# A change to a kernel

A Trainium2 kernel in Tile for eight cores. Each change is traced through the code before it is run; then its result is given, and at the end why.

## The inputs

From the reference program:

~~~python
D_MODEL = 1024
BATCH = 1
SEQ = 1024
DEPTH = 1
PLE_DIM = 256
CONV_HEADS = 8
CONV_HEAD_DIM = 64
CONV_WIDTH = CONV_HEADS * CONV_HEAD_DIM
CONV_K = 3
MLA_HEADS = 8
Q_LORA = 256
KV_LORA = 128
QK_NOPE = 64
QK_ROPE = 32
V_HEAD = 64
MLA_WIDTH = MLA_HEADS * V_HEAD
D_MIX = CONV_WIDTH + MLA_WIDTH
D_IN = 3 * CONV_WIDTH + Q_LORA + KV_LORA + QK_ROPE
D_FF = 2816
FFN_CONV_K = 3
Q_BLOCK = 128
ROPE_THETA = 10000.0
EPS = 1e-6
kernel_name = "hybrid_shortconv_mla_convffn_ple"
_first_inputs = setup_float32
_narrow_inputs = setup_float32
~~~

The reference program's inputs, by name, type and shape, before any split over the cores:

~~~text
x: bfloat16 [1, 1024, 1024]
p: bfloat16 [1, 1, 1024, 256]
norm_mix_g: bfloat16 [1, 1024]
w_in: bfloat16 [1, 1024, 1952]
conv_w: bfloat16 [1, 3, 512]
q_norm_g: bfloat16 [1, 256]
w_uq: bfloat16 [1, 256, 768]
kv_norm_g: bfloat16 [1, 128]
w_ukv: bfloat16 [1, 128, 1024]
w_o: bfloat16 [1, 1024, 1024]
norm_ffn_g: bfloat16 [1, 1024]
w_up: bfloat16 [1, 1024, 5632]
ffn_conv_w: bfloat16 [1, 3, 5632]
ffn_conv_b: bfloat16 [1, 5632]
w_down: bfloat16 [1, 2816, 1024]
ple_norm_g: bfloat16 [1, 1024]
w_ple_gate: bfloat16 [1, 1024, 1024]
w_ple_proj: bfloat16 [1, 256, 1024]
final_norm_g: bfloat16 [1024]
~~~

## The kernel

This version passes the check below. Parts that the changes do not touch are left out, as marked.

~~~python
import ml_dtypes
import numpy as np
import concourse.bass as bass
import concourse.tile as tile
from concourse import mybir
from concourse.libnrt import CoreAddress, get_dma_mask_from_physical, logical_to_physical_core_id
BF = mybir.dt.bfloat16
F32 = mybir.dt.float32
ALU = mybir.AluOpType
ACTF = mybir.ActivationFunctionType
AX = mybir.AxisListType
G8 = [list(range(8))]
D = 1024
T = 128
NH = 8
EPS = 1e-6
DFF = 2816
PW = DFF // 4
FW = 384
def input_shard_spec():
    sh = ("core_a", "core_b", "hbm")
    return {"p": (None, None, sh, None)}
def kernel(tc, ins, outs):
# ... lines 24 to 26 left out
    E = mybir.EngineType
# ... lines 28 to 32 left out
    cos, sin = np.cos(ang), np.sin(ang)
    tbl = np.concatenate([cos, cos, -sin, sin], axis=1).astype(np.float32)
    tbl_d = nc.inline_tensor(tbl, name="ropetbl")
    hm = np.ones((8, 128, 2), dtype=np.float32)
    hm[0, :, 0] = 0.0
    hm[7, :, 1] = 0.0
# ... lines 39 to 47 left out
    with ExitStack() as es:
# ... lines 49 to 51 left out
        def after(i, j):
            tc.add_manual_dep(i.ins, j.ins.name, mybir.DependencyInfo(mybir.DependencyClass.Sync, mybir.DependencyReason.DATA),
                              reason="keep the DMA engines free for the exchange")
        nc.scalar.preload_act_table_set("natural_log_exp_and_others")
        wlat = wts.tile([128, 8, 416], BF, name="wlat")
        nc.scalar.dma_start(out=wlat[:, 0:2, :], in_=w_in[:, 0:2, 1536:1952])
        X = act.tile([128, D], BF, name="X")
        nc.sync.dma_start(out=X[:], in_=x[0, bass.ds(pid * T, T), :])
        ident = cst.tile([128, 128], BF, name="ident")
# ... lines 61 to 63 left out
        rows = cst.tile([8, 128], BF, name="rows")
        nc.scalar.dma_start(out=rows[0:8, :], in_=ins["norm_mix_g"][0].rearrange("(a b) -> a b", b=128))
        tb = cst.tile([128, 64], F32, name="tb")
        nc.sync.dma_start(out=tb[:], in_=tbl_d[bass.ds(pid * T, T), :])
        rows1 = cst.tile([16, 128], BF, name="rows1")
# ... lines 69 to 71 left out
        wukv = wts.tile([128, 1024], BF, name="wukv")
        nc.sync.dma_start(out=wukv[:], in_=ins["w_ukv"][0])
        wuq = wts.tile([128, 2, 768], BF, name="wuq")
        nc.sync.dma_start(out=wuq[:], in_=ins["w_uq"][0].rearrange("(kt k) n -> k kt n", k=128))
        hmk = cst.tile([128, 2], F32, name="hmk")
        late = []
        def big(nm):
            return wts.tile([128, 2048], BF, tag="big", bufs=16, name=nm)
        rows2 = cst.tile([16, 128], BF, name="rows2")
        frow = cst.tile([4, 2 * FW], BF, name="frow")
        emk = cst.tile([128, 2], F32, name="emk")
        P_t = act.tile([128, 256], BF, name="P_t")
# ... lines 84 to 92 left out
        def small():
            if smalls:
                o, i_ = smalls.pop(0)
                late.append(nc.sync.dma_start(out=o, in_=i_))
        wcv = []
        for jh in range(2):
            vs = [None] * 3
            for i in (0, 2, 1):
# ... lines 101 to 103 left out
                if jh == 0 and i == 0:
                    XH = act.tile([2, D], BF, name="XH", tag="fct", bufs=4)
                    nc.sync.dma_start(out=XH[0:1, :], in_=x[0, bass.ds((pid * T + 1023) % 1024, 1), :])
                    nc.sync.dma_start(out=XH[1:2, :], in_=x[0, bass.ds((pid * T + 128) % 1024, 1), :])
                    nc.sync.dma_start(out=hmk[:], in_=hm_d[bass.ds(pid, 1), :, :].rearrange("o a b -> (o a) b"))
                if jh == 0 and i == 2:
                    wcv02 = dm
# ... lines 111 to 125 left out
        wup = wts.tile([128, 8, 2 * FW], BF, name="wup")
# ... lines 127 to 129 left out
        wpp = wts.tile([128, 2, D], BF, name="wpp")
# ... lines 131 to 134 left out
        def w_gate(a, b):
            for i in range(a, b):
                v = big(f"wg{i}")[:].rearrange("k (kt n) -> k kt n", kt=2)
                (late, late, late5, late5)[i].append(nc.sync.dma_start(out=v, in_=w_gt[:, i * 2:(i + 1) * 2, :]))
                wg.extend([v[:, 0, :], v[:, 1, :]])
        w_gate(0, 2)
        gfin = wts.tile([128, D], BF, name="gfin")
        late.append(nc.sync.dma_start(out=gfin[:], in_=ins["final_norm_g"].rearrange("(o n) -> o n", o=1).broadcast_to([128, D])))
        wd = []
        w_down = ins["w_down"][0].rearrange("(p q) n -> q p n", q=PW)
# ... lines 145 to 167 left out
        mhalf = cst.tile([128, 2], F32, name="mhalf")
        nc.gpsimd.memset(mhalf[:], -0.5)
        def rstd_of(ms, n=128, nm="", add=None):
            r = act.tile([n, 1], F32, name="rstd" + nm)
            if add is not None:
                me = act.tile([n, 1], F32, name="mse" + nm)
                nc.gpsimd.tensor_scalar(out=me[:], in0=ms, scalar1=add, scalar2=None, op0=ALU.add)
                ms = me[:]
            nc.gpsimd.tensor_tensor(out=r[:], in0=ms, in1=mhalf[0:n, 0:1], op=ALU.pow)
            return r
        def rstd_act(ms, add, nm):
            r = act.tile([128, 1], F32, name="rstd" + nm)
            if add is None:
                nc.scalar.activation(r[:], ms, ACTF.Ln)
            else:
                nc.scalar.activation(r[:], ms, ACTF.Ln, bias=add)
            nc.scalar.activation(r[:], r[:], ACTF.Exp, scale=-0.5)
            return r
        junk = act.tile([128, D], BF, name="junk")
        KH = [(0, 2), (2, 4), (4, 8)]
        kTh = [act.tile([98, 8, b - a, T], BF, name=f"kT{a}") for a, b in KH]
        kOf = [(i, h - a) for i, (a, b) in enumerate(KH) for h in range(a, b)]
        vA = act.tile([128, 8, 520], BF, name="vA")
        qT = act.tile([98, 8, T], BF, name="qT")
        yT = act.tile([128, 8, T], BF, name="yT")
        x2 = act.tile([128, D], F32, name="x2")
        wtmp = cst.tile([128, 1], F32, name="wtmp")
        pj = act.tile([128, D], F32, name="pj")
        ALL = {E.PE, E.DVE, E.Activation}
        SC = 96.0 ** -0.5
        zz = act.tile([128, 512], BF, name="zz", tag="pt", bufs=4)
        nc.gpsimd.memset(zz[:], 0.0)
        ones = act.tile([128, 128], F32, name="ones")
        nc.gpsimd.memset(ones[:], 1.0)
        kO = act.tile([98, 8, T], BF, name="kO", tag="kO")
        nc.gpsimd.memset(kO[96:98, :, :], 1.0)
        vO = act.tile([128, 8, 65], BF, name="vO")
        nc.gpsimd.memset(vO[:, :, 64:65], 1.0)
        kvs = ExitStack()
        cc = kvs.enter_context(tc.collective(replica_groups=G8, shared_outs=[k[:] for k in kTh] + [vA[:]], sems=4))
        wu8 = wukv[:].rearrange("l (h c) -> l h c", h=8)
        wq8 = wuq[:].rearrange("l k (h c) -> l k h c", h=8)
        with tc.psum_pool(name="ps1", bufs=1) as ps, tc.manual_schedule(engines=ALL | {E.Pool}):
            def tpose(dst, src, n=128):
                nc.tensor.transpose(dst, src, ident[0:n, 0:n])
            gv = cst.tile([128, 40], F32, name="gv")
            fcw = cst.tile([128, 6, 4], F32, name="fcw")
            vp = ps.tile([128, 40], BF, name="vp", tag="tp", bufs=2)
            lp = ps.tile([128, 512], F32, name="mm", bufs=5)
            k4 = ps.tile([96, 4, 128], F32, name="k4")
            def spin(n, w=390):
                for _ in range(n):
                    nc.tensor.matmul(k4[:].rearrange("a b c -> a (b c)")[:, 0:w], zz[:, 0:96], zz[:, 0:w], start=True, stop=True)
            spin(6)
            tpose(vp[:, 0:8], rows[0:8, :], 8)
            hT = act.tile([128, 8, 128], BF, name="hT", tag="H")
            hTn = act.tile([128, 8, 130], BF, name="hTn")
            hpA = ps.tile([128, 5, 128], BF, name="tp", bufs=2)
            hpB = ps.tile([128, 3, 128], BF, name="tp", bufs=2)
            ms = act.tile([128, 2], F32, name="ms")
            nc.vector.tensor_tensor_reduce(out=junk[:, 0:512], in0=X[:, 0:512], in1=X[:, 0:512], scale=1.0 / D, scalar=EPS,
                                           op0=ALU.mult, op1=ALU.add, accum_out=ms[:, 0:1])
            nc.scalar.activation(junk[:, 512:1024], X[:, 512:1024], ACTF.Square, scale=float(D) ** -0.5, accum_out=ms[:, 1:2])
            nc.scalar.copy(gv[:, 0:8], vp[:, 0:8])
            msx = act.tile([128, 1], F32, name="msx")
            nc.gpsimd.tensor_tensor(out=msx[:], in0=ms[:, 0:1], in1=ms[:, 1:2], op=ALU.add)
            rs = rstd_of(msx[:], nm="x")
            emx = act.tile([128, 1], F32, name="emx")
            nc.gpsimd.tensor_scalar(out=emx[:], in0=msx[:], scalar1=EPS, scalar2=None, op0=ALU.mult)
            for kt in range(8):
                tpose((hpA[:, kt, :] if kt < 5 else hpB[:, kt - 5, :]), X[:, kt * 128:(kt + 1) * 128])
            for a, b in ((0, 3), (3, 5)):
                nc.vector.tensor_tensor(out=hT[:, a:b, :], in0=hpA[:, a:b, :],
                                        in1=gv[:, a:b].unsqueeze(2).broadcast_to([128, b - a, 128]), op=ALU.mult)
            for kt in range(5, 8):
                nc.scalar.activation(hT[:, kt, :], hpB[:, kt - 5, :], ACTF.Copy, scale=gv[:, kt:kt + 1])
            def rstd_lat(m, nm):
                return rstd_act(m, emx[:], nm)
            spin(2)
            for kt in range(8):
                nc.tensor.matmul(lp[:, 256:416], hT[:, kt, :], wlat[:, kt, 256:416], start=kt == 0, stop=kt == 7)
            dgx = act.tile([128, 128], F32, name="dgx")
            nc.scalar.activation(dgx[:], ident[:], ACTF.Copy, scale=rs[:])
            lq = ps.tile([128, 512], F32, name="mm", bufs=5)
            for kt in range(8):
                nc.tensor.matmul(lq[:, 0:256], hT[:, kt, :], wlat[:, kt, 0:256], start=kt == 0, stop=kt == 7)
            rbp = ps.tile([128, 128], F32, name="mm", bufs=5)
            nc.tensor.matmul(rbp[:], ones[:], dgx[:], start=True, stop=True)
            rb = act.tile([128, 128], F32, name="rb")
            mk = act.tile([128, 1], F32, name="mk")
            nc.scalar.activation(junk[:, 0:128], lp[:, 256:384], ACTF.Square, scale=128.0 ** -0.5, accum_out=mk[:])
            rk = rstd_lat(mk[:], "k")
            mq = act.tile([128, 1], F32, name="mq")
            nc.scalar.activation(junk[:, 128:384], lq[:, 0:256], ACTF.Square, scale=1.0 / 16, accum_out=mq[:])
            rq = rstd_lat(mq[:], "q")
            vp = ps.tile([128, 40], BF, name="vp", tag="tp", bufs=2)
            tpose(vp[:, 0:15], rows1[0:15, :], 15)
            tbr = cst.tile([128, 64], F32, name="tbr")
            nc.vector.tensor_scalar(out=tbr[:], in0=tb[:], scalar1=rs[:], scalar2=None, op0=ALU.mult)
            def rope(dst, src, h, nm, tb=tb, mid=lambda: None):
                t1 = act.tile([128, h, 32], F32, name="rt1" + nm, tag="fct" if h > 1 else "rt1", bufs=4 if h > 1 else 1)
                t2 = act.tile([128, h, 32], F32, name="rt2" + nm, tag="fct" if h > 1 else "rt2", bufs=4 if h > 1 else 1)
                nc.vector.tensor_tensor(out=t1[:], in0=src, in1=tb[:, 0:32].unsqueeze(1).broadcast_to([128, h, 32]), op=ALU.mult)
                nc.vector.tensor_tensor(out=t2[:, :, 0:16], in0=src[:, :, 16:32],
                                        in1=tb[:, 32:48].unsqueeze(1).broadcast_to([128, h, 16]), op=ALU.mult)
                nc.vector.tensor_tensor(out=t2[:, :, 16:32], in0=src[:, :, 0:16],
                                        in1=tb[:, 48:64].unsqueeze(1).broadcast_to([128, h, 16]), op=ALU.mult)
                mid()
                nc.vector.tensor_tensor(out=dst, in0=t1[:], in1=t2[:], op=ALU.add)
            krt = act.tile([128, 1, 32], BF, name="krt")
            cN = act.tile([128, 128], BF, name="cN")
            cp = ps.tile([128, 128], BF, name="tp", bufs=2)
            def norm_c():
                nc.vector.tensor_scalar(out=cN[:], in0=lp[:, 256:384], scalar1=rk[:], scalar2=None, op0=ALU.mult)
                nc.vector.tensor_copy(gv[:, 8:23], vp[:, 0:15])
                tpose(cp[:], cN[:])
            rope(krt[:], lp[:, 384:416].rearrange("a (h b) -> a h b", h=1), 1, "k", tbr, norm_c)
            kps = []
            for h0, h1 in ((0, 2), (2, 4)):
                kp = ps.tile([96, h1 - h0, 128], F32, name="mm", bufs=5)
                nc.tensor.matmul(kp[64:96], krt[:, 0, :], ident[:].unsqueeze(1).broadcast_to([128, h1 - h0, 128]), start=True, stop=True)
                kps.append(kp)
            def hTn_(eng, a, b):
                eng.tensor_tensor(out=hTn[:, a:b, 1:129], in0=hT[:, a:b, :],
                                  in1=rb[:].unsqueeze(1).broadcast_to([128, b - a, 128]), op=ALU.mult)
            hsq = act.tile([128, 8, 2], F32, name="hsq")
            hht = act.tile([128, 8, 2], F32, name="hht")
            spin(1)
            qN = act.tile([128, 256], BF, name="qN")
            nc.vector.tensor_scalar(out=qN[:], in0=lq[:, 0:256], scalar1=rq[:], scalar2=None, op0=ALU.mult)
            def conv_mm(j, i, dst):
                for kt in range(8):
                    nc.tensor.matmul(dst, wcv[j // 2][i][:, kt, (j % 2) * 128:(j % 2 + 1) * 128], hTn[:, kt, :], start=kt == 0, stop=kt == 7)
            xss = {}
            def conv_sb(j, ct, a=0, b=3):
                if a == 0:
                    xss[j] = act.tile([128, 3, 130], F32, name="xs", bufs=2)
                nc.scalar.copy(xss[j][:, a:b, :], ct)
            def conv_ops(j):
                xs = xss[j]
                u = act.tile([128, 130], F32, name="u", bufs=2)
                t = act.tile([128, 128], F32, name="cvt", bufs=2)
                t2 = [act.tile([128, 128], F32, name="cvt2", bufs=2) for _ in range(2)]
                def tap(k, dst):
                    return lambda: nc.gpsimd.tensor_scalar(out=dst[:], in0=u[:, k:k + 128], scalar1=gv[:, 11 + 4 * k + j:12 + 4 * k + j],
                                                           scalar2=None, op0=ALU.mult)
                def add(k):
                    return lambda: nc.gpsimd.tensor_tensor(out=t[:], in0=t[:], in1=t2[k][:], op=ALU.add)
                return [lambda: nc.gpsimd.tensor_tensor(out=u[:], in0=xs[:, 0, :], in1=xs[:, 1, :], op=ALU.mult),
                        tap(0, t), tap(1, t2[0]), tap(2, t2[1]), add(0), add(1),
                        lambda: nc.gpsimd.tensor_tensor(out=yT[:, j, :], in0=xs[:, 2, 1:129], in1=t[:], op=ALU.mult)]
            def conv_dve(j):
                xs = xss[j]
                u = act.tile([128, 130], F32, name="u", bufs=2)
                nc.vector.tensor_tensor(out=u[:], in0=xs[:, 0, :], in1=xs[:, 1, :], op=ALU.mult)
                t = act.tile([128, 128], F32, name="cvt", bufs=2)
                nc.vector.tensor_scalar(out=t[:], in0=u[:, 0:128], scalar1=gv[:, 11 + j:12 + j], scalar2=None, op0=ALU.mult)
                for k in (1, 2):
                    nc.vector.scalar_tensor_tensor(out=t[:], in0=u[:, k:k + 128], scalar=gv[:, 11 + 4 * k + j:12 + 4 * k + j], in1=t[:],
                                                   op0=ALU.mult, op1=ALU.add)
                nc.vector.tensor_tensor(out=yT[:, j, :], in0=xs[:, 2, 1:129], in1=t[:], op=ALU.mult)
            def ksend(i):
                a, b = KH[i]
                return cc.remote_dma_broadcast_einops(
                    kTh[i][:].rearrange("d r h t -> d r (h t)"), kO[:, a:b, :].rearrange("d h t -> d (h t)"),
                    remote_sem=cc.sems[i], repeat="R p f -> S p R f")
            cT = act.tile([128, 128], BF, name="cT")
            nc.scalar.activation(cT[:], cp[:], ACTF.Copy, scale=gv[:, 8:9])
            nc.scalar.copy(rb[:], rbp[:])
            hTn_(nc.gpsimd, 5, 8)
            for i, h0 in enumerate((0, 2)):
                for h in (h0, h0 + 1):
                    nc.tensor.matmul(kps[i][0:64, h - h0, :], wu8[:, h, 0:64], cT[:], start=True, stop=True)
            qp = ps.tile([128, 2, 128], BF, name="tp", bufs=2)
            qnT = act.tile([128, 2, 128], BF, name="qnT")
            for k in range(2):
                tpose(qp[:, k, :], qN[:, k * 128:(k + 1) * 128])
            nc.tensor.matmul(k4[64:96], krt[:, 0, :], ident[:].unsqueeze(1).broadcast_to([128, 4, 128]), start=True, stop=True)
            for h in range(4, 8):
                nc.tensor.matmul(k4[0:64, h - 4, :], wu8[:, h, 0:64], cT[:], start=True, stop=True)
            nc.vector.tensor_tensor(out=qnT[:], in0=qp[:], in1=gv[:, 9:11].unsqueeze(2).broadcast_to([128, 2, 128]), op=ALU.mult)
            nc.scalar.copy(kO[0:96, 0:2, :], kps[0][:])
            inc = [ksend(0)]
            after(wcv02, nc.scalar.copy(kO[0:96, 2:4, :], kps[1][:]))
            inc.append(ksend(1))
            nc.scalar.copy(kO[0:96, 4:8, :], k4[:])
            hhp = ps.tile([128, 8, 2], BF, name="hhp", tag="tp", bufs=2)
            for kt in range(8):
                tpose(hhp[:, kt, :], XH[:, kt * 128:(kt + 1) * 128], 2)
            nc.vector.tensor_copy(hht[:], hhp[:])
            nc.vector.tensor_tensor(out=hsq[:], in0=hht[:], in1=hht[:], op=ALU.mult)
            nc.vector.tensor_tensor(out=hht[:], in0=hht[:], in1=gv[:, 0:8].unsqueeze(2).broadcast_to([128, 8, 2]), op=ALU.mult)
            ssp = ps.tile([128, 8, 2], F32, name="ssp", tag="tp", bufs=2)
            nc.tensor.matmul(ssp[:], ones[:], hsq[:], start=True, stop=True)
            msh = act.tile([128, 2], F32, name="msh")
            nc.vector.tensor_reduce(out=msh[:], in_=ssp[:].rearrange("p k h -> p h k"), axis=AX.X, op=ALU.add)
            rh = act.tile([128, 2], F32, name="rh")
            nc.gpsimd.tensor_scalar(out=rh[:], in0=msh[:], scalar1=1.0 / D, scalar2=EPS, op0=ALU.mult, op1=ALU.add)
            nc.gpsimd.tensor_tensor(out=rh[:], in0=rh[:], in1=mhalf[:], op=ALU.pow)
            nc.gpsimd.tensor_tensor(out=rh[:], in0=rh[:], in1=hmk[:], op=ALU.mult)
            inc.append(ksend(2))
            trig = cc.last_trigger
            rp = ps.tile([128, 8, 32], F32, name="mm", bufs=5)
            for k in range(2):
                nc.tensor.matmul(rp[:], qnT[:, k, :], wq8[:, k, :, 64:96], start=k == 0, stop=k == 1)
            qps = [ps.tile([96, 2, 128], F32, name="mm", bufs=5)]
            def qp_(i):
                for h in (2 * i, 2 * i + 1):
                    for k in range(2):
                        nc.tensor.matmul(qps[i][0:64, h % 2, :], wq8[:, k, h, 0:64], qnT[:, k, :], start=k == 0, stop=k == 1)
            def qr_(i):
                for h in (2 * i, 2 * i + 1):
                    nc.tensor.matmul(qps[i][64:96, h % 2, :], qrt[:, h, :], ident[:], start=True, stop=True)
            qrt = act.tile([128, 8, 32], BF, name="qrt")
            rope(qrt[:, 0:2], rp[:, 0:2], 2, "q0")
            qp_(0)
            vp2 = ps.tile([128, 512], F32, name="mm", bufs=5)
            nc.tensor.matmul(vp2[:], cT[:], wu8[:, :, 64:128], start=True, stop=True)
            nc.scalar.copy(vO[:, :, 0:64], vp2[:].rearrange("t (h c) -> t h c", h=8))
            hTn_(nc.gpsimd, 0, 5)
            nc.gpsimd.tensor_tensor(out=hTn[:, :, 0:130:129], in0=hht[:], in1=rh[:].unsqueeze(1).broadcast_to([128, 8, 2]), op=ALU.mult)
            incv = cc.remote_dma_broadcast_einops(vA[:], vO[:].rearrange("t h c -> t (h c)"),
                                                  remote_sem=cc.sems[3], repeat="R p f -> S p R f")
            qps += [ps.tile([96, 2, 128], F32, name="mm", bufs=5) for _ in range(3)]
            rope(qrt[:, 2:8], rp[:, 2:8], 6, "q")
            qp_(1)
            qr_(0)
            nc.scalar.copy(qT[0:96, 0:2, :], qps[0][:])
            qp_(2)
            qp_(3)
            for i in range(1, 4):
                qr_(i)
            nc.vector.tensor_copy(qT[0:96, 2:4, :], qps[1][:])
            for i in range(2, 4):
                nc.scalar.copy(qT[0:96, 2 * i:2 * i + 2, :], qps[i][:])
            with kvs:
                for dm in late:
                    after(dm, trig)
                for i, n, dst in ((0, inc[0], kTh[0][:]), (1, inc[1], kTh[1][:]), (2, inc[2], kTh[2][:]), (3, incv, vA[:])):
                    cc.wait_inc(cc.sems[i], n, acquire=[dst])
        yM = act.tile([128, 8, 64], BF, name="yM")
        x1 = act.tile([128, D], F32, name="x1")
        x1b = act.tile([128, D], BF, name="H")
        m1 = act.tile([128, 4], F32, name="m1")
        pT = act.tile([128, 2, 128], BF, name="pT")
        hfO = act.tile([128, 8, T], BF, name="hfO", tag="kO")
        hfT = act.tile([128, 64 * T], BF, name="hfT")
        HC = [(0, 1), (1, 2), (2, 4), (4, 6), (6, 8)]
        hfA = [hfT[:, a * 8 * T:b * 8 * T].rearrange("p (r k t) -> p r k t", r=8, k=b - a) for a, b in HC]
        hfk = [hfA[i][:, :, kt - a, :] for i, (a, b) in enumerate(HC) for kt in range(a, b)]
        hfs = ExitStack()
        with tc.psum_pool(name="ps2", bufs=1, reuse_waits="tile") as ps, tc.manual_schedule(engines=ALL | {E.Pool}):
            nms, s1t, m3s, pts, os_ = {}, {}, {}, {}, {}
            def S(i):
                h, n = i // 2, i % 2
                s1 = s1t[i] = ps.tile([128, 512], F32, name="s1", bufs=3)
                nc.tensor.matmul(s1[:], qT[0:96, h, :], kTh[kOf[h][0]][0:96, n * 4:(n + 1) * 4, kOf[h][1], :], start=True, stop=True)
            def R(i):
                b, c = i // 4, i % 4
                if c == 0:
                    nms[b] = act.tile([128, 2, 2], F32, name="nm", bufs=2)
                nc.vector.tensor_reduce(out=nms[b][:, c // 2, c % 2:c % 2 + 1], in_=s1t[i][:], axis=AX.X, op=ALU.max, negate=True)
            def M(b):
                m3 = m3s[b] = act.tile([128, 2, 2], BF, name="m3", bufs=2)
                mm = act.tile([128, 2], F32, name="mmn", bufs=2)
                for e in range(2):
                    nc.gpsimd.tensor_scalar(out=mm[:, e:e + 1], in0=nms[b][:, e, 0:1], scalar1=nms[b][:, e, 1:2], scalar2=None, op0=ALU.min)
                nc.gpsimd.tensor_copy(m3[:, :, 0], mm[:])
                nc.gpsimd.tensor_tensor(out=m3[:, :, 1], in0=mm[:], in1=m3[:, :, 0], op=ALU.subtract)
            def mp_(b):
                mp = ps.tile([2, 2, 128], BF, name="mp", bufs=1)
                for i in range(2):
                    nc.tensor.transpose(mp[:, i, :], m3s[b][:, i, :], ident[:])
                nc.scalar.copy(qT[96:98, b * 2:b * 2 + 2, :], mp[:])
            def s2_(h, n):
                s2 = ps.tile([128, 4, 128], F32, name="s2", bufs=2)
                for r in range(4):
                    nc.tensor.matmul(s2[:, r, :], kTh[kOf[h][0]][:, n * 4 + r, kOf[h][1], :], qT[:, h, :], start=True, stop=True)
                pt = pts[h, n] = act.tile([128, 4, 128], BF, name="pt", bufs=4)
                nc.scalar.activation(pt[:], s2[:], ACTF.Exp, scale=SC)
            def o_(h, n):
                b, i = h // 2, h % 2
                if i == 0 and n == 0:
                    os_[b] = ps.tile([128, 2, 65], F32, name="o", bufs=1)
                for r in range(4):
                    nc.tensor.matmul(os_[b][:, i, :], pts[h, n][:, r, :], vA[:, n * 4 + r, h * 65:(h + 1) * 65],
                                     start=n == 0 and r == 0, stop=n == 1 and r == 3)
            def N(b):
                o = os_[b]
                rz = act.tile([128, 2], F32, name="rz", bufs=2)
                nc.vector.reciprocal(rz[:], o[:, :, 64])
                nc.vector.tensor_tensor(out=yM[:, b * 2:b * 2 + 2, :], in0=o[:, :, 0:64],
                                        in1=rz[:].unsqueeze(2).broadcast_to([128, 2, 64]), op=ALU.mult)
            def y_(b):
                yp = ps.tile([128, 128], BF, name="yp", tag="mp", bufs=1)
                nc.tensor.transpose(yp[:], yM[:, 2 * b:2 * b + 2, :].rearrange("a b c -> a (b c)"), ident[:])
                nc.scalar.copy(yT[:, 4 + b, :], yp[:])
            def rows_T():
                vp = ps.tile([128, 40 + 256], BF, name="vp", tag="mp", bufs=1)
                nc.tensor.transpose(vp[:, 0:16], rows2[:], ident[0:16, 0:16])
                srcs = [frow[:, 128 + 256 * gu + 128 * i:256 + 256 * gu + 128 * i] for i in range(2) for gu in range(2)]
                srcs += [frow[:, bass.ds(par * 640, 128)], frow[:, bass.ds(640 - par * 640, 128)]]
                for i, src in enumerate(srcs):
                    nc.tensor.transpose(vp[:, 16 + i * 4:20 + i * 4], src, ident[0:4, 0:4])
                for k in range(2):
                    nc.tensor.transpose(vp[:, 40 + k * 128:168 + k * 128], P_t[:, k * 128:(k + 1) * 128], ident[:])
                nc.scalar.copy(gv[:, 24:40], vp[:, 0:16])
                nc.scalar.copy(fcw[:].rearrange("p i k -> p (i k)"), vp[:, 16:40])
                nc.scalar.copy(pT[:].rearrange("p k t -> p (k t)"), vp[:, 40:296])
            op = []
            hx = slice(0, 512), slice(512, 768), slice(768, 1024)
            def x_():
                for n in range(3):
                    op.append(ps.tile([128, 512], F32, name="s1", bufs=3)[:, 0:hx[n].stop - hx[n].start])
                    nc.tensor.matmul(op[n], ident[:], X[:, hx[n]], start=True, stop=False)
            def w_(kt, last=False, ns=(0, 1, 2)):
                for n in ns:
                    nc.tensor.matmul(op[n], yT[:, kt, :], wo[kt][:, hx[n]], start=False, stop=last)
            cvt = {}
            def cv_(j, c, t=None, k=None):
                t = j if t is None else t
                k = c if k is None else k
                if k == 0:
                    cvt[t] = ps.tile([128, 3, 130], F32, name="cv", bufs=1)
                conv_mm(j, (0, 2, 1)[c], cvt[t][:, k, :])
            pq = []
            hfc = []
            def pump(n):
                for f in pq[:n]:
                    f()
                del pq[:n]
            def SR(i):
                S(i)
                if i % 4 == 3 and i > 8:
                    N(i // 4 - 2)
                R(i)
                if i % 4 == 3:
                    M(i // 4)
                    if i == 7:
                        hfc.append(hfs.enter_context(tc.collective(replica_groups=G8, shared_outs=[hfT[:]], sems=5)))
                    pump(4)
            for i in range(7):
                SR(i)
                if i in (2, 3):
                    cv_(i - 2, 0, "a", i - 2)
                if i in (5, 6):
                    cv_(i - 5, 1, "c", i - 5)
                if i == 3:
                    for j in range(2):
                        conv_sb(j, cvt["a"][:, j:j + 1, :], 0, 1)
            for j in range(2):
                conv_sb(j, cvt["c"][:, j:j + 1, :], 1, 2)
            for b in range(2):
                h = 2 * b
                mp_(b)
                if b > 0:
                    cv_(0, 2, "b", 0)
                    o_(h - 1, 0)
                    o_(h - 1, 1)
                SR(4 * b + 7)
                s2_(h, 0)
                SR(4 * b + 8)
                s2_(h, 1)
                SR(4 * b + 9)
                s2_(h + 1, 0)
                o_(h, 0)
                if b > 0:
                    y_(b - 1)
                SR(4 * b + 10)
                s2_(h + 1, 1)
                o_(h, 1)
            cv_(1, 2, "b", 1)
            mp_(2)
            for j in range(2):
                conv_sb(j, cvt["b"][:, j:j + 1, :], 2, 3)
# ... lines 543 to 588 left out
            ms1 = act.tile([128, 1], F32, name="msf")
            def sq1(n):
                nc.scalar.activation(junk[:, hx[n]], op[n], ACTF.Square, scale=float(D) ** -0.5, accum_out=m1[:, n:n + 1])
# ... lines 592 to 594 left out
            sqj = act.tile([128, 256], F32, name="gt", tag="fct", bufs=4)
            nc.vector.tensor_tensor_reduce(out=sqj[:], in0=x1b[:, hx[1]], in1=x1b[:, hx[1]], scale=1.0 / D, scalar=EPS,
                                           op0=ALU.mult, op1=ALU.add, accum_out=m1[:, 1:2])
            nc.vector.tensor_scalar(out=ms1[:], in0=m1[:, 0:1], scalar1=m1[:, 1:2], scalar2=m1[:, 2:3], op0=ALU.add, op1=ALU.add)
            nc.scalar.copy(x1b[:, hx[0]], op[0])
            r1 = rstd_act(ms1[:], None, "f")
            nc.vector.tensor_copy(x1b[:, hx[2]], op[2])
            dg = act.tile([128, 128], BF, name="dg")
            nc.vector.tensor_scalar(out=dg[:], in0=ident[:], scalar1=r1[:], scalar2=None, op0=ALU.mult)
            nc.vector.tensor_copy(x1[:, hx[2]], op[2])
            for n in range(2):
                nc.scalar.copy(x1[:, hx[n]], op[n])
        with tc.psum_pool(name="ps3", bufs=1, reuse_waits="tile") as ps, tc.manual_schedule(engines={E.PE, E.DVE, E.Activation}):
            cc = hfc[0]
            incs = []
            wsp = wup[:, 0, :]
            def send(c):
                incs.append(cc.remote_dma_broadcast_einops(
                    hfA[c].rearrange("p r a t -> p r (a t)"), hfO[:, HC[c][0]:HC[c][1], :].rearrange("p a t -> p (a t)"),
                    remote_sem=cc.sems[c], repeat="R p f -> S p R f"))
                if c == 3:
                    for dm in late2:
                        after(dm, cc.last_trigger)
            ps.tile([128, 2, 512], F32, name="pad")
            hps = [ps.tile([128, 2, 128], F32, name=f"tp{c}") for c in range(4)]
            spt = hps[3][:].rearrange("p a b -> p (a b)")
            pjp = [ps.tile([128, 512], F32, name=f"pj{n}") for n in range(2)]
# ... lines 622 to 624 left out
            for _ in range(5):
                nc.tensor.matmul(spt, wsp[:, 128:256], wsp[:, 128:384], start=True, stop=True)
            for c, (a, b) in enumerate(HC):
                hp = hps[(c + 1) % 4] if c < 4 else ps.tile([128, 2, 128], F32, name="tp1")
                for kt in range(a, b):
                    nc.tensor.matmul(hp[:, kt - a, :], x1b[:, kt * 128:(kt + 1) * 128], dg[:], start=True, stop=True)
                if c in (1, 3):
                    for kt in range(a, b):
                        nc.scalar.activation(hfO[:, kt, :], hp[:, kt - a, :], ACTF.Copy, scale=gv[:, 24 + kt:25 + kt])
                else:
                    nc.vector.tensor_tensor(out=hfO[:, a:b, :], in0=hp[:, 0:b - a, :],
                                            in1=gv[:, 24 + a:24 + b].unsqueeze(2).broadcast_to([128, b - a, 128]), op=ALU.mult)
                send(c)
            for n in range(2):
                nc.scalar.copy(pj[:, n * 512:(n + 1) * 512], pjp[n][:])
            nc.scalar.activation(wtmp[:], hfO[:, 7, 0:1], ACTF.Silu)
        ups = ExitStack()
        ps = ups.enter_context(tc.psum_pool(name="ps4", bufs=1, reuse_waits="tile"))
        def up_tile(i):
            return ps.tile([128, 8, 128], F32, name=f"up{i}")
        def wup_(kt, i, gu):
            return wup[:, kt, 128 + 256 * gu + 128 * i:256 + 256 * gu + 128 * i]
# ... lines 647 to 658 left out
        sT = act.tile([128, 4, 8, T], BF, name="sT", tag="vA")
        sA = [sT[:, 0], sT[:, 1], sT[64:128, 2], sT[64:128, 3]]
        wtap = act.tile([128, 2], F32, name="wtap")
        sB = act.tile([128, D], BF, name="sB")
        nc.gpsimd.memset(sB[64:128, :], 0.0)
        with tc.collective(replica_groups=G8, shared_outs=[sT[:]], sems=4) as cc:
          with ups, tc.manual_schedule(engines=ALL | {E.Pool}):
            incs = []
            def center(a, w, n):
                t = act.tile([128, D], F32, name="fct", bufs=4)[:, 0:n]
                nc.scalar.activation(t, a, ACTF.Identity, bias=w[3], scale=w[1])
                return t
            def outer(t, a, w, n):
                nc.vector.scalar_tensor_tensor(out=t[:, 1:n], in0=a[:, 0:n - 1], scalar=w[0], in1=t[:, 1:n], op0=ALU.mult, op1=ALU.add)
                nc.vector.scalar_tensor_tensor(out=t[:, 0:n - 1], in0=a[:, 1:n], scalar=w[2], in1=t[:, 0:n - 1], op0=ALU.mult, op1=ALU.add)
            def conv(a, w, n):
                t = center(a, w, n)
                outer(t, a, w, n)
                return t
            def taps(i):
                return [fcw[:, i, k:k + 1] for k in range(4)]
            def send(i, src, op, dms):
                incs.append(cc.remote_dma_broadcast_einops(sA[i], src.rearrange("c (r t) -> c r t", r=8),
                                                           remote_sem=cc.sems[i], rearrange="R P S F -> S P R F"))
                for dm in dms:
                    after(dm, op)
            nc.vector.tensor_tensor(out=wtap[:], in0=fcw[:, 5, 0:3:2], in1=emk[:], op=ALU.mult)
            runs = [((1 - pid // 4) * 4, 4), ((pid // 4) * 4 + (1 - (pid // 2) % 2) * 2, 2), (pid // 2 * 2 + 1 - par, 1)]
            def up(i, seq):
                for kt, gu in seq:
                    for o, n in runs:
                        nc.tensor.matmul(abs_[i][gu][:, bass.ds(o, n), :], wup_(kt, i, gu), hfk[kt][:, bass.ds(o, n), :],
                                         start=kt == 0 and n == 4, stop=kt == 7 and n != 2)
                return [a[:].rearrange("c r t -> c (r t)") for a in abs_[i]]
            def glu(i, ts, dms):
                nc.scalar.activation(ts[0], ts[0], ACTF.Silu)
                sO = act.tile([128, D], BF, name="sO", bufs=2)
                send(i, sO[:], (nc.gpsimd, nc.vector)[i].tensor_tensor(out=sO[:], in0=ts[0], in1=ts[1], op=ALU.mult), dms)
            ab0 = up(0, [(kt, gu) for gu, a, b in ((1, 0, 4), (0, 0, 2), (1, 4, 6), (0, 2, 6), (1, 6, 8), (0, 6, 8)) for kt in range(a, b)])
            t0 = [None, conv(ab0[1], taps(1), D)]
# ... lines 699 to 720 left out
            eg = act.tile([128, 2], F32, name="eg")
            nc.vector.tensor_tensor(out=eg[:], in0=af[:, 512:514], in1=wtap[:], op=ALU.mult)
            nc.vector.tensor_tensor(out=t[:, 0:512:511], in0=t[:, 0:512:511], in1=eg[:], op=ALU.add)
            sgA = act.tile([128, D], F32, name="fct", bufs=4)[64:128]
            nc.scalar.activation(sgA, tA[0:64], ACTF.Silu)
            sO = act.tile([128, D], BF, name="sO", bufs=2)
            op = nc.vector.tensor_tensor(out=sO[64:128, :], in0=sgA, in1=tA[64:128], op=ALU.mult)
            send(2, sO[64:128, :], op, [])
            sg = act.tile([128, D], F32, name="fct", bufs=4)[64:128, 0:512]
# ... lines 730 to 732 left out
          for i in range(4):
            cc.wait_inc(cc.sems[i], incs[i], acquire=[sA[i]])
        nc.scalar.copy(sT[0:64, 2, 0:4, :], sT[64:128, 2, 4:8, :])
        nc.scalar.activation(wtmp[64:128], sT[64:128, 2, 0, 0:1], ACTF.Sigmoid)
        bS = act.tile([128, 2, T], BF, name="bS")
        for h in range(2):
            nc.vector.tensor_tensor(out=bS[64 - 64 * h:128 - 64 * h], in0=sT[64:128, 3, 4 * h:4 * h + 4:2, :],
                                    in1=sT[64:128, 3, 4 * h + 1:4 * h + 4:2, :], op=ALU.add)
        x2b = act.tile([128, D], BF, name="H")
        ppT = act.tile([128, 8, T], BF, name="ppT")
        with tc.psum_pool(name="ps5", bufs=1, reuse_waits="tile") as ps, \
# ... lines 744 to 746 left out
            gps = [ps.tile([128, 512], F32, name=f"gp{q}")[:, 0:cols[q].stop - cols[q].start] for q in range(2)]
            dn = [ps.tile([128, 512], F32, name=f"dn{n}")[:, 0:dcol[n].stop - dcol[n].start] for n in range(2)]
            hp = [ps.tile([128, 2, 256], F32, name="tp", bufs=2)]
            hp.append(ps.tile([128, 2, 256], F32, name="tp", bufs=2))
            dn.append(ps.tile([128, 512], F32, name="dn2")[:, 0:dcol[2].stop - dcol[2].start])
            gps.append(ps.tile([128, 512], F32, name="gp2")[:, 0:256])
            m2 = act.tile([128, 4], F32, name="m2")
            def dn_(i, n):
                for r in range(len(wd[i])):
                    nc.tensor.matmul(dn[n], bS[:, r, :] if i == 3 else sT[:, i, r, :], wd[i][r][:, dcol[n]],
                                     start=(i == 0 and r == 0), stop=(i == 3 and r == 1))
            def x2_(n):
                nc.vector.tensor_tensor(out=x2b[:, dcol[n]], in0=dn[n], in1=x1[:, dcol[n]], op=ALU.add)
            def sq2(n):
                nc.scalar.activation(junk[:, dcol[n]], x2b[:, dcol[n]], ACTF.Square, scale=float(D) ** -0.5, accum_out=m2[:, n:n + 1])
            def x2f(n):
                nc.vector.tensor_tensor(out=x2[:, dcol[n]], in0=dn[n], in1=x1[:, dcol[n]], op=ALU.add)
            def t2_(c):
                if c >= 2:
                    hp.append(ps.tile([128, 2, 256], F32, name="tp", bufs=2))
                for i in range(2):
                    nc.tensor.matmul(hp[c][:, i, 0:128], x2b[:, (2 * c + i) * 128:(2 * c + i + 1) * 128], ident[:], start=True, stop=True)
            def ev(c):
                if c % 2 == 0:
                    for i in range(2):
                        kt = 2 * c + i
                        nc.scalar.activation(ppT[:, kt, :], hp[c][:, i, 0:128], ACTF.Copy, scale=gv[:, 32 + kt:33 + kt])
                else:
                    nc.vector.tensor_tensor(out=ppT[:, 2 * c:2 * c + 2, :], in0=hp[c][:, :, 0:128],
                                            in1=gv[:, 32 + 2 * c:34 + 2 * c].unsqueeze(2).broadcast_to([128, 2, 128]), op=ALU.mult)
            def gate(q, k0, k1):
                for kt in range(k0, k1):
                    nc.tensor.matmul(gps[q], ppT[:, kt, :], wg[kt][:, cols[q]], start=kt == 0, stop=kt == 7)
# ... lines 780 to 800 left out
            gate(1, 0, 4)
            nc.vector.tensor_scalar(out=m2[:, 3:4], in0=m2[:, 0:1], scalar1=m2[:, 2:3], scalar2=EPS, op0=ALU.add, op1=ALU.add)
            ms2 = act.tile([128, 1], F32, name="msp")
            nc.vector.tensor_tensor(out=ms2[:], in0=m2[:, 3:4], in1=m2[:, 1:2], op=ALU.add)
            r2 = rstd_of(ms2[:], nm="p")
            x2f(0)
# ... lines 807 to 809 left out
            gps.append(ps.tile([128, 512], F32, name="dn0")[:, 0:128])
# ... lines 811 to 813 left out
            m4 = act.tile([128, 4], F32, name="m4")
            m5 = act.tile([128, 2], F32, name="m5")
            gts = {}
            def sg_(q):
                gts[q] = act.tile([128, 512], F32, name="gt", tag="fct", bufs=4)[:, 0:cols[q].stop - cols[q].start]
                nc.scalar.activation(gts[q], gps[q], ACTF.Sigmoid, scale=r2[:])
            def mu_(q):
                nc.vector.tensor_tensor(out=gts[q], in0=gts[q], in1=pj[:, cols[q]], op=ALU.mult)
            def ad_(q):
                nc.vector.tensor_tensor(out=x3[:, cols[q]], in0=gts[q], in1=x2[:, cols[q]], op=ALU.add)
            def sq(q, sl):
                nc.scalar.activation(junk[:, sl], x3[:, sl], ACTF.Square, scale=float(D) ** -0.5, accum_out=m4[:, q:q + 1])
            def fin(q):
                nc.gpsimd.tensor_tensor(out=xg[:, cols[q]], in0=x3[:, cols[q]], in1=gfin[:, cols[q]], op=ALU.mult)
            for q in range(4):
                sg_(q)
                mu_(q)
                if q == 0:
                    nc.gpsimd.tensor_tensor(out=x3[:, cols[0]], in0=gts[0], in1=x2[:, cols[0]], op=ALU.add)
                    fin(0)
                elif q == 1:
# ... lines 835 to 839 left out
            sq(1, slice(640, 896))
            nc.vector.tensor_tensor_reduce(out=gts[3], in0=x3[:, 896:D], in1=x3[:, 896:D], scale=1.0 / D, scalar=EPS,
                                           op0=ALU.mult, op1=ALU.add, accum_out=m4[:, 2:3])
            nc.vector.tensor_scalar(out=m5[:, 1:2], in0=m4[:, 0:1], scalar1=m4[:, 1:2], scalar2=m4[:, 2:3], op0=ALU.add, op1=ALU.add)
            rz = rstd_of(m5[:, 1:2], nm="z")
            nc.vector.tensor_tensor(out=xg[:, 640:D], in0=x3[:, 640:D], in1=gfin[:, 640:D], op=ALU.mult)
            oO = act.tile([128, D], BF, name="oO")
            nc.vector.tensor_scalar(out=oO[:, 0:640], in0=xg[:, 0:640], scalar1=rz[:], scalar2=None, op0=ALU.mult)
            nc.scalar.activation(oO[:, 640:1024], xg[:, 640:1024], ACTF.Copy, scale=rz[:])
        with ExitStack():
            oA = act.tile([128, 8, D], BF, name="oA", tag="hfT")
            rows_of = out[0].rearrange("(r t) n -> t r n", r=8)
            with tc.collective(replica_groups=G8, shared_outs=[oA[:]], sems=7) as cc:
                def route(arm, src, dst):
                    base = arm.logical - arm.logical % 8
                    a, b = (logical_to_physical_core_id(base + r, arm.node_id_4) for r in (src, dst))
                    return CoreAddress.from_physical(b), get_dma_mask_from_physical(a, b)
# ... lines 857 to 870 left out
~~~

## The check

Each version is built for the chip and then run in the instruction-level simulator with its race detector on. The run must end, and the outputs must be finite and agree with the reference within bounds. A version can fail by a data race, a semaphore race, a deadlock, NaN or inf, wrong values, a read of memory that it has not written, or a refusal by the build. The simulator fills memory that was never written with NaN and refuses most reads of bytes that still belong to an earlier tile. Tile gives a tile its slot at its first write; tiles of one tag take their slots in the order in which the code first writes them, while other ready work may be reordered; a deadlock over slots is found when the kernel is built. The race detector takes semaphore waits and drains, with what follows from them, as order. Queue order serves between TensorE's matmuls and transposes, except in the row-tile case below; on another engine it does not order a compute instruction's write after an earlier compute instruction's read, whatever the distance. It also counts as data races, when nothing orders them, two engines on one PSUM bank and 32-partition quadrant, reads included; two matmuls from different row tiles of one tiling mode into one bank and quadrant; and two Pool instructions in which different Q7 cores both read or both write the same 16 partitions, the cores being counted from each operand's start partition. A wait on an engine's compute instruction covers its earlier compute instructions. Most reads of SBUF or PSUM bytes last written under another tensor's name are refused, padding included.

## Change 1, to the kernel above

~~~diff
--- before.py
+++ after.py
@@ -218,7 +218,7 @@
             def spin(n, w=390):
                 for _ in range(n):
                     nc.tensor.matmul(k4[:].rearrange("a b c -> a (b c)")[:, 0:w], zz[:, 0:96], zz[:, 0:w], start=True, stop=True)
-            spin(6)
+            spin(7)
             tpose(vp[:, 0:8], rows[0:8, :], 8)
             hT = act.tile([128, 8, 128], BF, name="hT", tag="H")
             hTn = act.tile([128, 8, 130], BF, name="hTn")
@@ -227,8 +227,8 @@
             ms = act.tile([128, 2], F32, name="ms")
             nc.vector.tensor_tensor_reduce(out=junk[:, 0:512], in0=X[:, 0:512], in1=X[:, 0:512], scale=1.0 / D, scalar=EPS,
                                            op0=ALU.mult, op1=ALU.add, accum_out=ms[:, 0:1])
+            nc.scalar.copy(gv[:, 0:8], vp[:, 0:8])
             nc.scalar.activation(junk[:, 512:1024], X[:, 512:1024], ACTF.Square, scale=float(D) ** -0.5, accum_out=ms[:, 1:2])
-            nc.scalar.copy(gv[:, 0:8], vp[:, 0:8])
             msx = act.tile([128, 1], F32, name="msx")
             nc.gpsimd.tensor_tensor(out=msx[:], in0=ms[:, 0:1], in1=ms[:, 1:2], op=ALU.add)
             rs = rstd_of(msx[:], nm="x")
@@ -291,6 +291,8 @@
                 eng.tensor_tensor(out=hTn[:, a:b, 1:129], in0=hT[:, a:b, :],
                                   in1=rb[:].unsqueeze(1).broadcast_to([128, b - a, 128]), op=ALU.mult)
             hsq = act.tile([128, 8, 2], F32, name="hsq")
+            msh = act.tile([128, 2], F32, name="msh")
+            ssp = ps.tile([128, 8, 2], F32, name="ssp", tag="tp", bufs=2)
             hht = act.tile([128, 8, 2], F32, name="hht")
             spin(1)
             qN = act.tile([128, 256], BF, name="qN")
@@ -351,20 +353,6 @@
             after(wcv02, nc.scalar.copy(kO[0:96, 2:4, :], kps[1][:]))
             inc.append(ksend(1))
             nc.scalar.copy(kO[0:96, 4:8, :], k4[:])
-            hhp = ps.tile([128, 8, 2], BF, name="hhp", tag="tp", bufs=2)
-            for kt in range(8):
-                tpose(hhp[:, kt, :], XH[:, kt * 128:(kt + 1) * 128], 2)
-            nc.vector.tensor_copy(hht[:], hhp[:])
-            nc.vector.tensor_tensor(out=hsq[:], in0=hht[:], in1=hht[:], op=ALU.mult)
-            nc.vector.tensor_tensor(out=hht[:], in0=hht[:], in1=gv[:, 0:8].unsqueeze(2).broadcast_to([128, 8, 2]), op=ALU.mult)
-            ssp = ps.tile([128, 8, 2], F32, name="ssp", tag="tp", bufs=2)
-            nc.tensor.matmul(ssp[:], ones[:], hsq[:], start=True, stop=True)
-            msh = act.tile([128, 2], F32, name="msh")
-            nc.vector.tensor_reduce(out=msh[:], in_=ssp[:].rearrange("p k h -> p h k"), axis=AX.X, op=ALU.add)
-            rh = act.tile([128, 2], F32, name="rh")
-            nc.gpsimd.tensor_scalar(out=rh[:], in0=msh[:], scalar1=1.0 / D, scalar2=EPS, op0=ALU.mult, op1=ALU.add)
-            nc.gpsimd.tensor_tensor(out=rh[:], in0=rh[:], in1=mhalf[:], op=ALU.pow)
-            nc.gpsimd.tensor_tensor(out=rh[:], in0=rh[:], in1=hmk[:], op=ALU.mult)
             inc.append(ksend(2))
             trig = cc.last_trigger
             rp = ps.tile([128, 8, 32], F32, name="mm", bufs=5)
@@ -384,17 +372,28 @@
             vp2 = ps.tile([128, 512], F32, name="mm", bufs=5)
             nc.tensor.matmul(vp2[:], cT[:], wu8[:, :, 64:128], start=True, stop=True)
             nc.scalar.copy(vO[:, :, 0:64], vp2[:].rearrange("t (h c) -> t h c", h=8))
-            hTn_(nc.gpsimd, 0, 5)
-            nc.gpsimd.tensor_tensor(out=hTn[:, :, 0:130:129], in0=hht[:], in1=rh[:].unsqueeze(1).broadcast_to([128, 8, 2]), op=ALU.mult)
             incv = cc.remote_dma_broadcast_einops(vA[:], vO[:].rearrange("t h c -> t (h c)"),
                                                   remote_sem=cc.sems[3], repeat="R p f -> S p R f")
             qps += [ps.tile([96, 2, 128], F32, name="mm", bufs=5) for _ in range(3)]
-            rope(qrt[:, 2:8], rp[:, 2:8], 6, "q")
+            hhp = ps.tile([128, 8, 2], BF, name="hhp", tag="tp", bufs=2)
+            for kt in range(8):
+                tpose(hhp[:, kt, :], XH[:, kt * 128:(kt + 1) * 128], 2)
+            nc.vector.tensor_copy(hht[:], hhp[:])
+            nc.vector.tensor_tensor(out=hsq[:], in0=hht[:], in1=hht[:], op=ALU.mult)
+            nc.tensor.matmul(ssp[:], ones[:], hsq[:], start=True, stop=True)
+            nc.vector.tensor_tensor(out=hht[:], in0=hht[:], in1=gv[:, 0:8].unsqueeze(2).broadcast_to([128, 8, 2]), op=ALU.mult)
+            rope(qrt[:, 2:8], rp[:, 2:8], 6, "q", mid=lambda: nc.vector.tensor_reduce(
+                out=msh[:], in_=ssp[:].rearrange("p k h -> p h k"), axis=AX.X, op=ALU.add))
             qp_(1)
             qr_(0)
             nc.scalar.copy(qT[0:96, 0:2, :], qps[0][:])
             qp_(2)
             qp_(3)
+            rh = act.tile([128, 2], F32, name="rh")
+            nc.gpsimd.tensor_scalar(out=rh[:], in0=msh[:], scalar1=1.0 / D, scalar2=EPS, op0=ALU.mult, op1=ALU.add)
+            nc.gpsimd.tensor_tensor(out=rh[:], in0=rh[:], in1=mhalf[:], op=ALU.pow)
+            nc.gpsimd.tensor_tensor(out=rh[:], in0=rh[:], in1=hmk[:], op=ALU.mult)
+            nc.gpsimd.tensor_tensor(out=hTn[:, :, 0:130:129], in0=hht[:], in1=rh[:].unsqueeze(1).broadcast_to([128, 8, 2]), op=ALU.mult)
             for i in range(1, 4):
                 qr_(i)
             nc.vector.tensor_copy(qT[0:96, 2:4, :], qps[1][:])
@@ -512,7 +511,7 @@
                     cv_(i - 2, 0, "a", i - 2)
                 if i in (5, 6):
                     cv_(i - 5, 1, "c", i - 5)
-                if i == 3:
+                if i == 4:
                     for j in range(2):
                         conv_sb(j, cvt["a"][:, j:j + 1, :], 0, 1)
             for j in range(2):
~~~

### Trace

1. Hunks in order.
   - `spin(6)` becomes `spin(7)`: one more matmul from `zz` into `k4`.
   - `nc.scalar.copy(gv[:, 0:8], vp[:, 0:8])` moves ahead of the Square on ScalarE.
   - The `msh` and `ssp` tile calls (SBUF; PSUM tag "tp", bufs=2) move up to `hsq`.
   - The `hhp`/`hht`/`hsq`/`ssp`/`msh`/`rh` block leaves its place before `ksend(2)`.
   - In the vO hunk, `hTn_(nc.gpsimd, 0, 5)` and the edge write of `hTn[:, :, 0:130:129]` are removed. The `hhp` block returns before `rope(..., 6, "q", mid=...)`, where `mid` now holds the reduce of `ssp`. The `rh` ops and the edge write return after `qp_(3)`.
   - `conv_sb` of cvt["a"] moves from i == 3 to i == 4.

2. The extra spin writes `k4` columns 0:390 with start and stop set. The later real writes to `k4` are start=True matmuls on the same queue, and `zz` is memset before. The count has no other user.

3. Does the moved `gv` copy read a written `vp`? `tpose(vp[:, 0:8], rows[0:8, :], 8)` stands above it. The Square needs only `X`. Swapping the two creates no cycle, because the transpose waits for neither.

4. Does the early `ssp` tile call take a "tp" slot out of turn? A slot is taken at first write. The writes run cp, qp, hhp, ssp in the code. hhp needs a slot of an older tile: cp is released by the `cT` activation, qp by the `qnT` multiply. ssp then takes the other one. Both releasing reads are issued before the `hhp` transposes, so the cycle is absent.

5. Could the two ropes block on tag "fct", bufs=4? `XH` sits there, then rt1q0, rt2q0, rt1q, rt2q: five tiles. The fifth needs the slot of an older tile, perhaps XH's. XH's last reads are the eight `tpose(hhp[:, kt, :], XH...)` on TensorE, now before rope "q". They wait on "tp" slots and not on rope "q", so VectorE can proceed.

6. Does `mid` wait in a ring? VectorE: copy `hht`, `hsq`, scale `hht`, three rope multiplies, reduce of `ssp`, add. TensorE: `hhp` transposes, `ssp` matmul after `hsq`, then `qp_(1)`. The `ssp` matmul needs `hsq`, issued earlier on VectorE. For tag "mm", qps[3] may wait for `rp` to be read by rope "q"; that is after the `ssp` matmul on TensorE, so the chain is acyclic.

7. The `rh` chain reads `msh` written by the reduce, then `mhalf` and `hmk`. All operands are SBUF, legal for Pool. The edge write reads `hht` after its scaling and `rh` after its last op. Its columns are only 0 and 129.

8. `conv_sb` at i == 4: cvt["a"] is filled at i = 2 (k = 0) and i = 3 (k = 1). The next "cv" tile, "c", is first written at i = 5. The reads at i = 4 precede that, so bufs=1 still rotates.

9. Now the removed `hTn_` call. Who writes `hTn[:, 0:5, 1:129]`? The printed writers left are `hTn_(nc.gpsimd, 5, 8)`, covering kt 5, 6, 7 columns 1 to 128, and the edge write, covering columns 0 and 129 of all eight kt. No added line carries `hTn_(…, 0, 5)`. The header offsets agree: the hunks change the length by 0, +2, -14 and +11, giving the -1 in `-512` against `+511`, so nothing sits between hunks.

10. Who reads it? `conv_mm` runs `hTn[:, kt, :]` for kt = 0..7. First call: i = 2 in `for i in range(7)`, `cv_(0, 0, "a", 0)`, kt = 0, start=True, moving operand 130 columns. Columns 1 to 128 have no write; the same holds for kt = 1 to 4, while kt = 5 to 7 are complete. The tile has its own name, and the left-out lines 543 to 588 come after this read, so they cannot supply it. The lines left out earlier precede the `hTn` tile call.

11. Consequence: 128 of 130 columns in five of eight kt slabs are unwritten when TensorE streams them. The simulator has NaN there; past that read it would go into `cvt`, `xs`, `yT` and the output.

12. Weighing: the remaining moves order themselves by data waits. The unwritten read is certain on every schedule and is met at the first convolution matmul, before any output exists. The forecast is a read of never-written memory; NaN further on is the second way to see the same fault.

Verdict before the run: it reads memory that it has not written, or goes out of bounds (chance of passing: 3 in 100).

### Result

The version read memory that it had not written, or went out of bounds.

~~~text
concourse.bass_interp.WorkerFailure: Worker process crashed during simulation: 2 (exit code 1), 5 (exit code 1), 6 (exit code 1)
Worker 2 raised RuntimeError: Attempt to read data for sbuf tensor hTn_256 (id: 66) accessed memory that's partially uninitialized
(The other workers' errors are in this exception's `raised`, and on stderr.)
~~~

## Trying a fix

Steps 9 and 10 found this fault. The message's `hTn_256` is the tile `hTn`, and "partially uninitialized" fits its unwritten slabs 0 to 4, columns 1 to 128, beside written edges and slabs 5 to 7. Numbers 2, 5 and 6 are crashed workers; id 66 names the tensor.

~~~diff
--- before.py
+++ after.py
@@ -373,4 +373,5 @@
             nc.tensor.matmul(vp2[:], cT[:], wu8[:, :, 64:128], start=True, stop=True)
             nc.scalar.copy(vO[:, :, 0:64], vp2[:].rearrange("t (h c) -> t h c", h=8))
+            hTn_(nc.gpsimd, 0, 5)
             incv = cc.remote_dma_broadcast_einops(vA[:], vO[:].rearrange("t h c -> t (h c)"),
                                                   remote_sem=cc.sems[3], repeat="R p f -> S p R f")
~~~

The restored multiply writes slabs 0 to 4, columns 1 to 128, so with slabs 5 to 7 and the later edge write all 8 × 130 columns are written before the convolutions. It needs only `hT` and `rb`, both produced earlier, and adds no tile. The remaining risk is a fault the crash hid in the moved `ssp`, `mid` or `conv_sb` lines; their waits form no cycle, so that risk weighs little. Chance of passing: 92 in 100.

The patched version passed the check.

The pass confirms that the restored multiply closes the gap and that the moved `ssp`, `mid` and `conv_sb` lines pass the check beside it, though no run tested a hunk alone. It cures the fault, since the slabs hold real data; it was not run on a chip. It takes back one removal and keeps the other moves, with the multiply in its old place before `incv`. By the code, directly behind `hTn_(nc.gpsimd, 5, 8)` would be another place (not run).

## Why change 1 failed

The deciding rule is that most reads of bytes never written are refused, the convolution matmuls' reads here included; it comes from the message and the stated check. Before the change the removed call wrote these columns ahead of the convolutions, and Tile ordered their matmuls after it.

The error is the simulator's. By the code a chip would multiply whatever bytes lie in that SBUF into the convolution, giving wrong results (not run).

The trace in hindsight. The forecast was right, and by the real cause. Step 9 decided it, by counting the remaining writers of `hTn`; step 10 followed them to the first reader.

The closings of steps 5 and 6 on slots are borne out by the build: it produced a program, so Tile found no slot deadlock, and the patched version ran to its end with those lines as moved. Step 10 touches left-out lines only to place them after the read or before the `hTn` tile call. The NaN of step 11 was never reached, because the simulator refused the read.

To carry over. When a change moves or removes lines that fill one tile by several slice writes, list every remaining writer with its index range and check that together the writes ahead of each read cover what it reads.
